# A change to a kernel

A Trainium2 kernel in raw Bass. Each change is traced through the code before it is run; then its result is given, and at the end why.

## The inputs

From the reference program:

~~~python
D_MODEL = 1024
BATCH = 1
SEQ = 1024
DEPTH = 1
CHUNK = 64
Q_BLOCK = 128
HEAD_DIM = D_MODEL // 16
NEG_INF = -1e30
H_A = 4
H_IDX = 4
D_IDX = HEAD_DIM // 2
TOPK_MAX = 256
H_B = 4
CONV_K = 4
H_C = 4
N_PREV_CHUNKS = 8
MAX_REL_PAST = 128
N_REL = CHUNK + MAX_REL_PAST
H_D = 4
DQ_D = HEAD_DIM // 2
W_A = H_A * HEAD_DIM
W_B = H_B * HEAD_DIM
W_C = H_C * HEAD_DIM
W_D = H_D * 2 * DQ_D
W_BRANCH = W_A
N_BRANCH = 4
COL_SIZES = (W_A, W_A, W_A, H_IDX * D_IDX, D_IDX, H_IDX,
             W_B, W_B, W_B, H_B, H_B, W_B,
             W_C, W_C, W_C,
             W_D, W_D, W_D)
C_IN = sum(COL_SIZES)
N_GROUPS = 4
EXPERTS_PER_GROUP = 8
N_EXPERTS = N_GROUPS * EXPERTS_PER_GROUP
TOP_K_INNER = 2
F_EXPERT = D_MODEL // 2
MOE_BLOCK = 128
kernel_name = 'hybrid_gated_dsa_mlstm_band_diffattn_hmoe'
_drawn_inputs = setup_inputs
def setup_inputs(seed: int = 0) -> dict:
    key = jax.random.key(seed)
    ks = jax.random.split(key, 24)
    f32 = jnp.float32
    nl = DEPTH
    def nrm(k, shape, scale):
        return jax.random.normal(k, shape, f32) * scale
    return {
        'x': nrm(ks[0], (BATCH, SEQ, D_MODEL), 1.0),
        'norm_mix_g': 1.0 + nrm(ks[1], (nl, D_MODEL), 0.01),
        'w_in': nrm(ks[2], (nl, D_MODEL, C_IN), D_MODEL ** -0.5),
        'conv_w': nrm(ks[3], (nl, CONV_K, 2 * W_B), CONV_K ** -0.5),
        'conv_b': nrm(ks[4], (nl, 2 * W_B), 0.01),
        'mlstm_i_bias': nrm(ks[5], (nl, H_B), 0.1),
        'mlstm_f_bias': jnp.linspace(3.0, 6.0, H_B, dtype=f32)[None, :] + nrm(ks[6], (nl, H_B), 0.1),
        'mlstm_norm_g': 1.0 + nrm(ks[7], (nl, W_B), 0.01),
        'relpos_bias': nrm(ks[8], (nl, H_C, N_REL), 0.1),
        'diff_lambda': nrm(ks[9], (nl, 4, DQ_D), 0.1),
        'diff_norm_g': 1.0 + nrm(ks[10], (nl, W_D), 0.01),
        'w_branch': nrm(ks[11], (nl, N_BRANCH, W_BRANCH, D_MODEL), W_BRANCH ** -0.5),
        'w_gate': nrm(ks[12], (nl, D_MODEL, N_BRANCH * D_MODEL), D_MODEL ** -0.5),
        'w_out': nrm(ks[13], (nl, D_MODEL, D_MODEL), (N_BRANCH * D_MODEL) ** -0.5),
        'norm_ffn_g': 1.0 + nrm(ks[14], (nl, D_MODEL), 0.01),
        'router_group_w': nrm(ks[15], (nl, D_MODEL, N_GROUPS), D_MODEL ** -0.5),
        'router_group_b': nrm(ks[16], (nl, N_GROUPS), 0.01),
        'router_expert_w': nrm(ks[17], (nl, D_MODEL, N_EXPERTS), D_MODEL ** -0.5),
        'router_expert_b': nrm(ks[18], (nl, N_EXPERTS), 0.01),
        'expert_w1': nrm(ks[19], (nl, N_EXPERTS, D_MODEL, F_EXPERT), D_MODEL ** -0.5),
        'expert_w3': nrm(ks[20], (nl, N_EXPERTS, D_MODEL, F_EXPERT), D_MODEL ** -0.5),
        'expert_w2': nrm(ks[21], (nl, N_EXPERTS, F_EXPERT, D_MODEL), F_EXPERT ** -0.5),
        'final_norm_g': 1.0 + nrm(ks[22], (D_MODEL,), 0.01),
    }
def setup_inputs(seed=0):
    import zlib
    import numpy as np
    out = dict(_drawn_inputs(seed))
    spreads = {}
    factors = {'norm_mix_g': 2.824,
     'conv_b': 27.349,
     'mlstm_i_bias': 64.0,
     'mlstm_norm_g': 45.869,
     'relpos_bias': 8.0,
     'diff_lambda': 4.0,
     'diff_norm_g': 27.688,
     'router_group_b': 31.801,
     'router_expert_b': 11.526,
     'final_norm_g': 31.862,
     'norm_ffn_g': 5.579}
    for name, (base, spread) in spreads.items():
        noise = np.random.default_rng([zlib.crc32(name.encode()), seed]).standard_normal(out[name].shape)
        drawn = base * np.exp(spread * noise) if base else spread * noise
        out[name] = jnp.asarray(drawn.astype(out[name].dtype))
    for name, factor in factors.items():
        out[name] = (out[name] * factor).astype(out[name].dtype)
    return out
~~~

## The kernel

This version passes the check below. Parts that the changes do not touch are left out, as marked.

~~~python
from contextlib import ExitStack
from functools import partial
import concourse.bass as bass
from concourse import mybir
F32 = mybir.dt.float32
F32R = mybir.dt.float32r
I32 = mybir.dt.int32
U32 = mybir.dt.uint32
ALU = mybir.AluOpType
ACT = mybir.ActivationFunctionType
AX = mybir.AxisListType
P = 128
SEQ = 1024
DM = 1024
NT = SEQ // P
KC = DM // P
CH = 64
HD = 64
NH = 4
W = NH * HD
DI = 32
# ... lines 22 to 28 left out
NG, EG, NE = 4, 8, 32
FE = 512
FT = FE // P
CAP = 96
# ... lines 33 to 39 stand in the diff
NGT = 4 * KC
# ... lines 41 to 53 left out
def chained(eng, chain):
    sem, count = chain
    def link(ins):
        count[0] += 1
        ins.then_inc(sem, 1)
        eng.wait_ge(sem, count[0])
    return link
def build(nc, a):
    ctx = ExitStack()
    with ctx:
        first = 16512
        ctx.enter_context(nc.sbuf_tensor("sbuf_room", [P, 207 * 256], F32))
        def sb(name, shape, at_kb, dt=F32):
            return nc.alloc_sbuf_tensor_at(name, shape, dt, offset=first + int(at_kb * KB))
        early = []
        def sem(name):
            return nc.alloc_semaphore(name=name)
# ... lines 71 to 73 left out
        def dram(name, shape, dt=F32):
            return nc.dram_tensor(name, shape, dt, kind="Internal").ap()
        s = Shared()
        s.sb, s.sem, s.dram = sb, sem, dram
        s.dve_chain, s.act_chain, s.pool_chain = ((sem(n), [0]) for n in ("dve_chain", "act_chain", "pool_chain"))
        s.psum = ctx.enter_context(nc.psum_tensor("psum", [P, 8, 512], F32))
# ... lines 80 to 128 left out
        s.shifted = dram("shifted", [P, NH, 768])
        s.negm_rows = dram("negm_rows", [NT, NH, P])
# ... lines 131 to 137 stand in the diff
        s.wb = [sb(f"wbr{i}", [P, 4, 2, P], 192 + 4 * i) for i in range(2)]
        s.wb_lo = [sb(f"wb_lo{i}", [P, 4, 2, P], 192 + 4 * i, F32R) for i in range(2)]
        s.wb_hi = [sb(f"wb_hi{i}", [P, 4, 2, P], (200, 172)[i], F32R) for i in range(2)]
        s.sem = early_sem
        project(nc, a, s)
        attend(nc, a, s)
        s.sem = late_sem = s.spare = sem
# ... lines 145 to 150 left out
            return nc.alloc_semaphore(name=name, num=numbers.pop(0))
# ... lines 152 to 161 stand in the diff
        s.ov_f = sb("ov_f", [1, 2, N_OV], 202.5)
        s.ov_i = sb("ov_i", [1, 2, N_OV], 202.75, I32)
# ... lines 164 to 170 left out
        s.a_high, s.a_low, s.a_used = sem("a_high"), sem("a_low"), sem("a_used")
# ... lines 172 to 175 left out
        def load_a(eng, e, j, q, done=None):
            eng.dma_start(s.wa[j][q][:, :, :, :], a["expert_up"][bass.ds(e, 1), q].rearrange("o p c m n -> (o p) c m n")
                          ).then_inc(s.wa_in[j][q] if done is None else done, 16)
        def load_b(eng, e, j, q, done=None):
# ... lines 180 to 182 left out
        s.sem = fresh_sem
        mix(nc, a, s)
        routing = route(nc, a, s)
        s.sem = late_sem
# ... lines 187 to 215 left out
    sb, sem, psum = s.sb, s.sem, s.psum
# ... lines 217 to 226 left out
    rows = [sb(f"rows{i}", [NH, SEQ], 64 + 4 * i) for i in range(4)]
# ... lines 228 to 258 left out
    squared = s.squared
# ... lines 260 to 890 left out
def attend(nc, a, s):
    sb, sem, psum = s.sb, s.sem, s.psum
# ... lines 893 to 897 left out
    zeros = sb("zeros", [CAP, DM], 191.25)
# ... lines 899 to 920 left out
    zeros_ready, zeros_stored, gate_taken = sem("zeros_ready"), sem("zeros_stored"), sem("gate_taken")
# ... lines 922 to 940 left out
    def before(u, of):
        mine = set(of(u))
        return max((v for v in range(u) if mine & set(of(v))), default=None)
# ... lines 944 to 961 left out
    BURST = 3 * KC
# ... lines 963 to 985 left out
    with nc.Block() as block:
        @block.sync
        def _(sp):
            def bring(kind, done):
# ... lines 990 to 993 left out
                dst = s.v1 if kind == "C" else s.v2
# ... lines 995 to 1000 left out
            for k in range(2 * NGT):
# ... lines 1002 to 1005 left out
# ... lines 1006 to 1015 stand in the diff
                for n, at in ((0, 12), (1, 41)):
                    if k == at:
# ... lines 1018 to 1022 left out
                if k == 54:
                    sp.wait_ge(out_normed, 2 * NT)
# ... lines 1025 to 1031 stand in the diff
            for k in range(2):
# ... lines 1033 to 1047 left out
        def _(act):
# ... lines 1049 to 1054 left out
            at, m = [0], [0]
            def copy_group():
# ... lines 1057 to 1059 left out
                if isinstance(what, str):
                    c, t0 = g0 % 2, g0 // 2 * 4
                    dst = k_of[what][:, c, t0 * P:(t0 + 4) * P]
                else:
                    dst = pt[m[0] % 4][:, 0:ng * P]
# ... lines 1065 to 1079 left out
            def scale(u):
# ... lines 1081 to 1431 left out
def mix(nc, a, s):
    sb, sem, psum = s.sb, s.sem, s.psum
# ... lines 1434 to 1438 left out
    NG_IN = 5
    gate = [sb(f"gate{i}", [P, SEQ], (160, 164, 168, 176, 180)[i]) for i in range(NG_IN)]
# ... lines 1441 to 1465 left out
    steps = [(d, m) for d in range(KC) for m in range(4)]
# ... lines 1467 to 1610 left out
def route(nc, a, s):
    sb, sem, psum = s.sb, s.sem, s.psum
# ... lines 1613 to 1616 left out
    ssq, rms = sb("ssq2", [P, NT], 201.5), sb("rms2", [P, NT], 201.5625)
    eps = sb("eps4", [P, 1], 201.625)
    hot_m, hot_c = sb("hot_m", [P, 2, NT, NE], 204.75, F32R), sb("hot_c", [P, 2, NT, CAP], 184, F32R)
# ... lines 1620 to 1632 left out
    hot = sb("r_hot", [P, 2, NT, NE], 178)
# ... lines 1634 to 1639 left out
    zeros = sb("zero_row", [P, DM // P], 177.9375)
# ... lines 1641 to 1643 left out
    out_ready, x2_ready, summed, rooted = sem("out_ready"), sem("x2_ready"), sem("summed4"), sem("rooted")
# ... lines 1645 to 1684 left out
        link = chained(pool, s.pool_chain)
# ... lines 1686 to 1691 left out
        exact = dict(allow_small_or_imprecise_dtypes=True)
# ... lines 1693 to 1716 left out
        late = s.late
# ... lines 1718 to 1756 left out
    def vector(dve):
        link = chained(dve, s.dve_chain)
# ... lines 1759 to 1908 left out
        link(nc.vector.tensor_reduce(out=v[:, 2, :], in_=g_e[:, :, :], axis=AX.X, op=ALU.add))
# ... lines 1910 to 1912 left out
        link(nc.vector.tensor_tensor(s.gates[:, 0, :], v[:, 7, :], v[:, 2, :], ALU.mult))
        link(nc.vector.tensor_tensor(s.gates[:, 1, :], s.gates[:, 0, :], v[:, 6, :], ALU.mult))
# ... lines 1915 to 1920 stand in the diff
            nc.tensor.matmul(at, triu[:, :], both[:, t0:t1, :].rearrange("p t e -> p (t e)"), start=True, stop=False)
            nc.tensor.matmul(at, ones[:, :], cum[:, t0:t1, :].rearrange("p t e -> p (t e)"), start=False,
# ... lines 1923 to 1964 left out
        def first_rows(rows, hots, stop=False, turn=False):
# ... lines 1966 to 2020 left out
        first_rows(h2[(EARLY + 1) % 2], oh_late[1][:, :], stop=True).then_inc(s.x_turned, 1)
# ... lines 2022 to 2025 left out
        def late_tokens():
# ... lines 2027 to 2032 stand in the diff
# ... lines 2033 to 2039 left out
    act_, hid = sb("gl", [CAP, FE], 192), sb("hid", [CAP, FE], 194)
    yo = [sb(f"yo{i}", [CAP, DM], 88 + 4 * i) for i in range(2)]
    idx = [sb(f"idx{i}", [CAP, 1], 200.5 + 0.0625 * i, I32) for i in range(2)]
    MORE = (SEQ - 1) // CAP
    late, asg = s.late, s.asg
    many = sb("l_many", [P, NE, MORE], 197)
    hot2, picked2 = sb("l_hot", [P, 2 * NT, NE], 198.25), sb("l_picked", [P, 2 * NT, NE], 204.75)
    cnt = sb("l_cnt", [P, 3, NE], 201)
# ... lines 2048 to 2053 stand in the diff
    idx_set, idx_seen = sem("idx_set"), sem("idx_seen")
    xT_ready, xT_high, xT_low = sem("xT_ready5"), sem("xT_high"), sem("xT_low")
    s.x_turned, s.rows_set = xT_ready, sem("rows_set")
    a_high, a_low, a_used = s.a_high, s.a_low, s.a_used
    b_high, b_low, b_used = sem("b_high"), sem("b_low"), sem("b_used")
    glu_ready, glu_half, hid_ready = sem("glu_ready"), sem("glu_half"), sem("hid_ready")
    hT_ready, hT_high, hT_low, y_taken = sem("hT_ready"), sem("hT_high"), sem("hT_low"), sem("y_taken")
    y_stored, y_half = s.y_stored, sem("y_half")
    ov = {n: sem("ov_" + n) for n in ("go", "idx", "rows", "weights", "xT", "xT_taken", "up", "glu", "half",
                                      "hid", "hT", "hT_taken", "y", "y_taken", "stored")}
    UP, Y = 4, 6
    def up_bank(i, j):
        return Y if isinstance(i, int) and (i, j) == (0, 0) else UP
    Y_END = 0
    hT_of = {False: (hT_hi, hT_lo), True: (xT_hi[0], xT_lo[0])}
    w_first = sb("w_first", [P, 2048], 88, F32R)
    def hi_a(i, j, q):
        at = w_hi[(6 * j + q) % 4]
        if isinstance(i, int) and (i, j) == (0, 0):
            at = s.w0_hi[q]
        elif isinstance(i, int) and (i, j, q) == (0, 1, 0):
            at = w_first
# ... lines 2076 to 2098 left out
    def y_banks(end=False):
        at = Y_END if end else Y
        return psum[0:CAP, at:at + 2, :]
# ... lines 2102 to 2108 left out
    def x_low_first(dve, r):
        dve.wait_ge(xT_high if r else s.x_half["high"], 1)
        nc.vector.tensor_tensor(half_of(xT_lo[0], r), psum[:, r, 0:4 * CAP], half_of(xT_hi[0], r).bitcast(F32),
                                ALU.subtract).then_inc(xT_low if r else s.x_half["low"], 1)
    s.x_low_first = x_low_first
    def loop(eng, body):
        for j in range(2):
            body(0, j, j == 0, False)
        with eng.Fori(1, NE // 2 - 1) as i:
            for j in range(2):
# ... lines 2119 to 2125 stand in the diff
            if before is not None:
# ... lines 2127 to 2134 stand in the diff
                for q in range(4):
                    sp.wait_ge(a_used, i * 8 + (4 * j - 8 + q + 1))
                    s.load_a(sp, i * 2 + j, j, q)
            if down:
                for q in range(2):
                    sp.wait_ge(b_used, i * 4 + (2 * j - 6 + q + 1))
                    s.load_b(sp, i * 2 + (j - 1), 1 - j, q)
        refill(1, 1, True, True)
        with sp.Fori(2, NE // 2) as i:
# ... lines 2144 to 2152 stand in the diff
            for q in range(4):
                s.load_a(sp, e, 0, q, ov["weights"])
# ... lines 2155 to 2157 left out
    def gpsimd(pool):
        def rows(j, done):
# ... lines 2160 to 2162 left out
        def body(i, j, start, last):
# ... lines 2164 to 2167 left out
            pool.tensor_copy(idx[j][:, :], s.tok_of[:, bass.ds(i * 2 + j, 1)]).then_inc(idx_set, 1)
            pool.wait_ge(idx_set, i * 2 + (j - 1))
# ... lines 2170 to 2179 stand in the diff
            pool.sem_inc(idx_seen, 1)
# ... lines 2181 to 2189 stand in the diff
            w_h = hi_a(i, j, q)
# ... lines 2191 to 2228 left out
        def body(i, j, start, last):
# ... lines 2230 to 2238 left out
            up(i, j, 1)
# ... lines 2240 to 2245 stand in the diff
            if not start:
# ... lines 2247 to 2253 left out
            if last:
# ... lines 2255 to 2260 stand in the diff
            pe.wait_ge(over_ready, 1)
            for q in range(2 * NT):
                ins = nc.tensor.matmul(psum[0:CAP, OVER, 0:N_OV + 1], over_c[:, q, :], over_b[:, q, :],
                                       start=(q == 0), stop=(q == 2 * NT - 1))
            ins.then_inc(over_used, 1)
        def body(b):
            pe.wait_ge(ov["rows"], b * 16 + 16)
            x_transposes(0).then_inc(ov["xT"], 1)
# ... lines 2269 to 2285 left out
    def scalar(act):
# ... lines 2287 to 2294 left out
        def high_b(i, j, q, used, end=False):
# ... lines 2296 to 2298 left out
            dst = hi_end(q) if end else hi_b(j, q)
            nc.scalar.activation(dst.rearrange("p f n -> p (f n)"),
                                 wb[j][q][:, :, :].rearrange("p f n -> p (f n)"), ACT.Copy).then_inc(b_high, 1)
        def x_high(i, j, first):
            act.wait_ge(xT_ready, i * 2 + (j + 1))
# ... lines 2304 to 2323 stand in the diff
            early = isinstance(i, int) and i == 0
            late = isinstance(i, int) and i == NE // 2 - 1
            if start:
# ... lines 2327 to 2330 left out
                nc.scalar.activation(half_of(xT_hi[0], 1), psum[:, 1, 0:4 * CAP], ACT.Copy).then_inc(xT_high, 1)
# ... lines 2332 to 2352 left out
            if not (start or last):
# ... lines 2354 to 2360 stand in the diff
            if late:
                for q in range(2):
                    high_b(i, 1, q, (a_used, i * 8 + 4), True)
            else:
# ... lines 2365 to 2374 stand in the diff
            act.wait_ge(ov["up"], b + 1)
            nc.scalar.activation(act_[:, :], psum[0:CAP, UP, :], ACT.Sigmoid).then_inc(ov["glu"], 1)
            act.wait_ge(ov["hT"], b + 1)
            nc.scalar.activation(h_flat(hT_ov), h_bank(), ACT.Copy).then_inc(ov["hT_taken"], 1)
            act.wait_ge(ov["y"], b + 1)
# ... lines 2380 to 2387 stand in the diff
            nc.vector.tensor_tensor(act_[:, :], psum[0:CAP, at, :], act_[:, :], ALU.mult).then_inc(half, 1)
            dve.wait_ge(half, value)
            return nc.vector.tensor_tensor(hid[:, :], psum[0:CAP, at + 1, :], act_[:, :], ALU.mult)
        def low_a(i, j, q):
            dve.wait_ge(a_high, i * 8 + (4 * j + q + 1))
            nc.vector.tensor_tensor(wa_lo[j][q][:, :, :, :].rearrange("p c m n -> p (c m n)"),
                                    wa[j][q][:, :, :, :].rearrange("p c m n -> p (c m n)"),
                                    hi_a(i, j, q).rearrange("p c m n -> p (c m n)").bitcast(F32),
                                    ALU.subtract).then_inc(a_low, 1)
        def low_b(i, j, q, end=False):
            dve.wait_ge(b_high, i * 4 + (2 * j + q + 1))
            high = hi_end(q) if end else hi_b(j, q)
            nc.vector.tensor_tensor(wb_lo[j][q][:, :, :].rearrange("p f n -> p (f n)"),
                                    wb[j][q][:, :, :].rearrange("p f n -> p (f n)"),
                                    high.rearrange("p f n -> p (f n)").bitcast(F32),
                                    ALU.subtract).then_inc(b_low, 1)
# ... lines 2404 to 2410 stand in the diff
            link(nc.vector.tensor_reduce(out=cnt[:, 0, :], in_=many[:, :, :], axis=AX.X, op=ALU.add))
            link(nc.vector.memset(cnt[:, 1, :], 1.0))
# ... lines 2413 to 2435 stand in the diff
            dve.wait_ge(glu_ready, i * 2 + (j + 1))
# ... lines 2437 to 2445 left out
            dve.wait_ge(hT_high, i * 2 + (j + 1))
# ... lines 2447 to 2454 stand in the diff
                low_b(i, 1, 0, True)
            else:
# ... lines 2457 to 2481 stand in the diff
            wide = [P, 2 * NT, N_OV + 1]
            nc.vector.tensor_tensor(over_b[:, :, :],
                                    late["b"][:, NE:NE + N_OV + 1].unsqueeze(1).to_broadcast(wide),
                                    line(5).unsqueeze(2).to_broadcast(wide), ALU.is_equal).then_inc(over_hot, 1)
            dve.wait_ge(over_hot, 1)
            for k in range(2):
                mine = slice(k * NT, (k + 1) * NT)
                ins = nc.vector.tensor_tensor(over_b[:, mine, :], over_b[:, mine, :].bitcast(F32),
                                              late["tok"][:, :].unsqueeze(2).to_broadcast([P, NT, N_OV + 1]),
                                              ALU.mult)
            ins.then_inc(over_ready, 1)
            dve.wait_ge(over_used, 1)
            nc.vector.tensor_copy(s.tok_of[:, NE:NE + N_OV], psum[0:CAP, OVER, 0:N_OV]).then_inc(over_tok, 1)
# ... lines 2495 to 2531 stand in the diff
            act.wait_ge(summed, t + 1)
            if t:
                act.wait_ge(rooted, t)
            nc.scalar.activation(junk[:, :], s.x2[t][:, :], ACT.Square,
                                 accum_out=ssq[:, t:t + 1]).then_inc(squared, 1)
            act.wait_ge(squared, NT + t + 1)
            nc.scalar.activation(rms[:, t:t + 1], ssq[:, t:t + 1], ACT.Sqrt, bias=eps[:, 0:1],
                                 scale=1.0 / DM).then_inc(rooted, 1)
# ... lines 2540 to 2561 stand in the diff
    w = i["w_in"][0].reshape(KC, P, -1)
    sizes = dict(qa=256, ka=256, va=256, qi=128, ki=32, wi=4, qb=256, kb=256, vb=256, ib=4, fb=4, ob=256,
                 qc=256, kc=256, vc=256, qd=256, kd=256, vd=256)
    col, at = {}, 0
    for n, z in sizes.items():
        col[n] = w[:, :, at:at + z]
# ... lines 2568 to 2571 left out
    out = {
# ... lines 2573 to 2588 left out
        "expert_up": np.stack([i[n][0].reshape(NE, 4, 2, P, FE) for n in ("expert_w1", "expert_w3")],
                              axis=4).transpose(0, 1, 3, 2, 4, 5),
# ... lines 2591 to 2610 left out
~~~

## The check

Each version is built for the chip and then run in the instruction-level simulator with its race detector on. The run must end, and the outputs must be finite and agree with the reference within bounds. A version can fail by a data race, a semaphore race, a deadlock, NaN or inf, wrong values, a read of memory that it has not written, or a refusal by the build. The simulator fills memory that was never written with NaN and refuses most reads of bytes that still belong to an earlier tile.

## Change 1, to the kernel above

~~~diff
--- before.py
+++ after.py
@@ -33,7 +33,9 @@
 N_OV = (2 * SEQ - NE) // CAP
 EARLY = 6
 ZERO_ROW = EARLY * P
-SLOTS = (NE + N_OV) * CAP
+LATE = 2
+NO_ROW = (NE - LATE) * CAP
+NO_ROW_OV = N_OV * CAP
 KB = 1024
 T_QI, T_KI, T_QB, T_KB, T_QC, T_KC, T_QA, T_KA, T_QD, T_KD = 0, 1, 2, 4, 6, 8, 10, 12, 14, 16
 NTT = 18
@@ -131,7 +133,7 @@
         s.spill = dram("spill", [2, P, 6 * SEQ])
         s.yT_back = dram("yT_back", [2, P, 2, SEQ])
         s.gate_pre = dram("gate_pre", [NGT, P, SEQ])
-        s.ys = dram("ys", [SLOTS, DM])
+        s.ys, s.ys_ov = dram("ys", [NO_ROW + 1, DM]), dram("ys_ov", [NO_ROW_OV + 1, DM])
         s.y_stored = [sem(f"y_stored{i}") for i in range(2)]
         s.x_in = [sem(f"x_in{i}") for i in range(NT)]
         s.squared = sem("squared")
@@ -152,10 +154,15 @@
         s.x2 = [sb(f"x2_{t}", [P, DM], 32 + 4 * t) for t in range(NT)]
         s.gates = sb("gates", [P, 2, NT], 202)
         s.row_of = sb("row_of", [P, 2 * NT], 202.125, I32)
+        s.ov_row = sb("ov_row", [P, 2 * NT], 206.75, I32)
+        s.slot_gate = sb("slot_gate", [CAP, NE], 200.25)
         s.tok_of = sb("tok_of", [CAP, NE + N_OV], 202.25, I32)
         s.totals = sb("totals", [P, NE], 203)
         s.asg = sb("asg", [P, 8, 2, NT], 203.125)
         s.late_ready, s.routed = sem("late_ready"), sem("routed")
+        s.gates_set, s.gates_summed = sem("gates_set"), sem("gates_summed")
+        s.rows_in = [sem(f"rows_in{t}") for t in range(NT)]
+        s.summed = sem("x2_summed")
         s.late = {n: sb("late_" + n, shape, at) for n, shape, at in (
             ("e", [P, NE], 196), ("steps", [P, (SEQ - 1) // CAP], 196.125), ("b", [P, NE + N_OV + 1], 196.25),
             ("c", [P, CAP], 196.5), ("tok", [P, NT], 196.875))}
@@ -1006,10 +1013,13 @@
                 sp.dma_start(s.gate_pre[k // 2, :, (k % 2) * 512:(k % 2 + 1) * 512], gate_out[k % 2][:, :]
                              ).then_inc(gate_stored[k % 2], 16)
                 if k in range(16, 30, 2):
-                    at = NE + (k - 16) // 2 * N_OV // 7
+                    at = (k - 16) // 2 * N_OV // 7
                     sp.wait_ge(zeros_ready, 1)
-                    sp.dma_start(s.ys[at * CAP:(at + N_OV // 7) * CAP, :].rearrange("(b p) n -> p b n", p=CAP),
+                    sp.dma_start(s.ys_ov[at * CAP:(at + N_OV // 7) * CAP, :].rearrange("(b p) n -> p b n", p=CAP),
                                  zeros[:, :].unsqueeze(1).to_broadcast([CAP, N_OV // 7, DM])).then_inc(zeros_stored, 16)
+                if k == 30:
+                    for rows, at in ((s.ys, NO_ROW), (s.ys_ov, NO_ROW_OV)):
+                        sp.dma_start(rows[at:at + 1, :], zeros[0:1, :]).then_inc(zeros_stored, 16)
                 if k == 9:
                     sp.dma_start(bias[:, :, :], bass.AP(s.shifted.tensor, P - 1,
                                                         [[NH * 768 - 1, P], [768, NH], [1, BAND]])).then_inc(bias_in, 16)
@@ -1025,7 +1035,7 @@
                     for n in range(2):
                         sp.dma_start(yT_again[n][:, :, :], s.yT_back[n]).then_inc(mix_in, 16)
                 if k == 56:
-                    sp.wait_ge(zeros_stored, 16 * 7)
+                    sp.wait_ge(zeros_stored, 16 * 9)
                     sp.wait_ge(y_ready, 2)
                     for d in range(2):
                         sp.dma_start(s.wb[d][:, :, :, :], a["w_branch"][d]).then_inc(mix_in, 16)
@@ -1915,6 +1925,10 @@
         numbers(EARLY, NT)
         dve.wait_ge(counted, 1)
         nc.vector.tensor_copy(s.totals[:, :], psum[:, 4, 0:NE]).then_inc(s.routed, 1)
+        for k in range(2):
+            ins = nc.vector.tensor_tensor(hot[:, k, :, :], hot[:, k, :, :],
+                                          s.gates[:, k, :].unsqueeze(2).to_broadcast([P, NT, NE]), ALU.mult)
+        ins.then_inc(s.gates_set, 1)
     def tensor(pe):
         def positions(t0, t1):
             at = psum[:, 7, t0 * NE:t1 * NE]
@@ -2027,6 +2041,14 @@
             pe.wait_ge(hot_ready, 2)
             tokens(EARLY, NT).then_inc(hot_used, 1)
         s.late_tokens = late_tokens
+        def slot_gates():
+            pe.wait_ge(s.gates_set, 1)
+            for k in range(2):
+                for t in range(NT):
+                    ins = nc.tensor.matmul(psum[0:CAP, 3, 0:NE], hot_c[:, k, t, :].bitcast(F32), hot[:, k, t, :],
+                                           start=(k == 0 and t == 0), stop=(k == 1 and t == NT - 1))
+            ins.then_inc(s.gates_summed, 1)
+        s.slot_gates = slot_gates
     return Engines(sync=sync, gpsimd=gpsimd, scalar=scalar, vector=vector, tensor=tensor)
 def experts(nc, a, s):
     sb, sem, psum = s.sb, s.sem, s.psum
@@ -2048,6 +2070,17 @@
     cmpj = sb("l_cmpj", [1, N_OV, NE], 197)
     over_b, over_c = sb("over_b", [P, 2 * NT, N_OV + 1], 0, F32R), sb("over_c", [P, 2 * NT, CAP], 4, F32R)
     OVER = 3
+    gate_slots, iota_set = sem("gate_slots"), sem("iota_set")
+    late_hot, late_low, late_ready = sem("late_hot"), sem("late_low"), sem("late_sums")
+    hotT = [sb(f"hotT{k}", [CAP, SEQ], 112 + 4 * k, F32R) for k in range(LATE)]
+    tok_iota = sb("tok_iota", [CAP, SEQ], 120)
+    tok_f = sb("tok_f", [CAP, LATE], 206.8125)
+    yl_hi = [sb(f"yl_hi{k}", [CAP, DM], 88 + 4 * k, F32R) for k in range(LATE)]
+    yl_lo = [sb(f"yl_lo{k}", [CAP, DM], 160 + 4 * k, F32R) for k in range(LATE)]
+    ov_rows = [sb(f"ov_rows{k}", [P, DM], 128 + 4 * k) for k in range(2)]
+    ov_in, ov_added, ov_listed = [sem(f"ov_in{k}") for k in range(2)], sem("ov_added"), sem("ov_listed")
+    def late_banks(t):
+        return (2, 4, 6, 0)[t % 4]
     ov_set, over_ready, over_used, over_tok = sem("ov_set"), sem("over_ready"), sem("over_used"), sem("over_tok")
     over_hot, ov_table = sem("over_hot"), sem("ov_table")
     table = sb("act_table", [P, 1], 203.875)
@@ -2119,7 +2152,7 @@
                 body(i, j, False, False)
         for j in range(2):
             body(NE // 2 - 1, j, False, j == 1)
-    def overflow(eng, body, before=None):
+    def overflow(eng, body, before=None, then=None):
         eng.wait_ge(ov_set, 1)
         blocks = eng.value_load(s.ov_i[0:1, 1, 0:1], min_val=0, max_val=N_OV)
         with eng.If(blocks > 0):
@@ -2127,8 +2160,15 @@
                 before()
             with eng.Fori(0, N_OV) as b:
                 body(b)
+            if then is not None:
+                then()
     def expert_of(eng, b):
         return eng.value_load(s.ov_i[0:1, 0, bass.ds(b, 1)], min_val=0, max_val=NE - 1)
+    s.fg, s.fg_in = sb("fg", [P, DM], 68), sem("fg_in")
+    def load_final_gain(sp):
+        sp.wait_ge(s.x_turned, NE)
+        sp.dma_start(s.fg[:, :], a["g_final"].partition_broadcast(P)).then_inc(s.fg_in, 16)
+    s.load_final_gain = load_final_gain
     def sync(sp):
         def refill(i, j, up, down):
             if up:
@@ -2144,9 +2184,11 @@
             for j in range(2):
                 refill(i, j, True, True)
         refill(NE // 2, 0, False, True)
+        s.load_final_gain(sp)
         def before():
             sp.wait_ge(ov_table, 1)
             sp.wait_ge(b_used, 2 * NE)
+            sp.wait_ge(late_ready, NT)
         def body(b):
             sp.wait_ge(ov["go"], b + 1)
             e = expert_of(sp, b)
@@ -2170,10 +2212,35 @@
             pool.sem_inc(idx_seen, 1)
             rows(j, xg_in[j])
         loop(pool, body)
+        exact = dict(allow_small_or_imprecise_dtypes=True)
+        pool.wait_ge(a_used, 4 * (NE - 1))
+        pool.iota(tok_iota[:, 0:ZERO_ROW], pattern=[[1, ZERO_ROW]], base=0, channel_multiplier=0, **exact)
+        pool.iota(tok_iota[:, ZERO_ROW:], pattern=[[1, SEQ - ZERO_ROW]], base=ZERO_ROW + 1, channel_multiplier=0,
+                  **exact).then_inc(iota_set, 1)
+        pool.wait_ge(s.rows_set, 1)
+        for j in range(2):
+            pool.wait_ge(y_stored[j], 16 * (NE // 2 - 1))
+        for k in range(2):
+            for t in range(NT):
+                if k:
+                    pool.wait_ge(s.rows_in[t], 16)
+                col = k * NT + t
+                pool.indirect_dma_start(s.x2[t][:, :], None, s.ys,
+                                        bass.IndirectOffsetOnAxis(ap=s.row_of[:, col:col + 1].bitcast(U32), axis=0),
+                                        compute_op=ALU.add).then_inc(s.rows_in[t], 16)
         def before():
             pool.wait_ge(over_tok, 1)
             pool.wait_ge(b_used, 2 * NE)
             pool.sem_inc(ov["go"], 1)
+        def then():
+            pool.wait_ge(ov_listed, 1)
+            for n in range(2 * NT):
+                if n >= 2:
+                    pool.wait_ge(ov_added, n - 1)
+                col = n % 2 * NT + n // 2
+                pool.indirect_dma_start(ov_rows[n % 2][:, :], None, s.ys_ov,
+                                        bass.IndirectOffsetOnAxis(ap=s.ov_row[:, col:col + 1].bitcast(U32), axis=0)
+                                        ).then_inc(ov_in[n % 2], 16)
         def body(b):
             pool.tensor_copy(idx[0][:, :], s.tok_of[:, bass.ds(b + NE, 1)]).then_inc(ov["idx"], 1)
             pool.wait_ge(ov["idx"], b + 1)
@@ -2181,9 +2248,7 @@
             rows(0, ov["rows"])
             pool.wait_ge(ov["stored"], b * 16 + 16)
             pool.sem_inc(ov["go"], 1)
-        overflow(pool, body, before)
-        for j in range(2):
-            pool.wait_ge(y_stored[j], 16 * (NE // 2 + j))
+        overflow(pool, body, before, then)
     def tensor(pe):
         def up(i, j, q):
             pe.wait_ge(a_low, i * 8 + (4 * j + q + 1))
@@ -2240,6 +2305,7 @@
             if start:
                 pe.wait_ge(xT_low, 1)
                 up(i, j, 2)
+                s.slot_gates()
             if not last:
                 pe.wait_ge(xg_in[1 - j], i * 16 + (16 + 16 * j))
                 x_transposes(1 - j).then_inc(xT_ready, 1)
@@ -2255,6 +2321,26 @@
                 down(i, 0, False, (1,))
         loop(pe, body)
         down(NE // 2 - 1, 1, False, end=True)
+        def late(t, k):
+            for h in range(2):
+                if t == 0:
+                    pe.wait_ge(late_low, k + 1 + k * h)
+                for r, y in enumerate((yl_hi[k], yl_lo[k])):
+                    ins = nc.tensor.matmul(psum[:, late_banks(t) + h, :], hotT[k][:, t * P:(t + 1) * P],
+                                           y[:, h * 512:(h + 1) * 512], start=(k == 0 and r == 0),
+                                           stop=(k == LATE - 1 and r == 1))
+            if k == LATE - 1:
+                ins.then_inc(late_ready, 1)
+        pe.wait_ge(late_hot, LATE)
+        late(0, 0)
+        late(1, 0)
+        late(0, 1)
+        late(1, 1)
+        for t in range(2, NT):
+            if t >= 4:
+                pe.wait_ge(s.summed, t - 3)
+            for k in range(LATE):
+                late(t, k)
         def before():
             pe.wait_ge(y_taken, NE - 1)
             pe.wait_ge(y_half, 2)
@@ -2304,20 +2390,26 @@
             if not first:
                 act.wait_ge(a_used, i * 8 + (4 * j - 4))
             nc.scalar.activation(x_flat(xT_hi[j]), x_banks(), ACT.Copy).then_inc(xT_high, 1)
-        def y_end(i):
-            act.wait_ge(y_stored[1], i * 16)
+        def y_late(k):
+            act.wait_ge(y_stored[k], 16 * (NE // 2 - 1))
+            col = NE - LATE + k
+            if k == 0:
+                act.wait_ge(b_used, 2 * (NE - 1))
+                nc.scalar.activation(yl_hi[0][:, :], y_banks().rearrange("p a b -> p (a b)"), ACT.Copy,
+                                     scale=s.slot_gate[:, col:col + 1]).then_inc(y_taken, 1)
+                return
             for h in range(2):
-                act.wait_ge(b_used, i * 4 + 3 + h)
-                half = slice(h * 512, (h + 1) * 512)
-                nc.scalar.activation(yo[1][:, half], y_banks(True)[:, h, :], ACT.Copy).then_inc(y_half, 1)
-                act.wait_ge(y_half, h + 1)
-                act.dma_start(s.ys[(i * 2 + 1) * CAP:(i * 2 + 2) * CAP, half], yo[1][:, half]).then_inc(y_stored[1], 16)
+                act.wait_ge(b_used, 2 * (NE - 1) + 1 + h)
+                nc.scalar.activation(yl_hi[1][:, h * 512:(h + 1) * 512], y_banks(True)[:, h, :], ACT.Copy,
+                                     scale=s.slot_gate[:, col:col + 1]).then_inc(y_half, 1)
         def y_out(i, j, first):
             act.wait_ge(b_used, i * 4 + (2 * j + 2))
             if not first:
                 act.wait_ge(y_stored[j], i * 16)
-            nc.scalar.activation(yo[j][:, :], y_banks().rearrange("p a b -> p (a b)"),
-                                 ACT.Copy).then_inc(y_taken, 1)
+            else:
+                act.wait_ge(gate_slots, 1)
+            nc.scalar.activation(yo[j][:, :], y_banks().rearrange("p a b -> p (a b)"), ACT.Copy,
+                                 scale=s.slot_gate[:, bass.ds(i * 2 + j, 1)]).then_inc(y_taken, 1)
             act.wait_ge(y_taken, i * 2 + (j + 1))
             act.dma_start(s.ys[bass.ds((i * 2 + j) * CAP, CAP), :], yo[j][:, :]).then_inc(y_stored[j], 16)
         def body(i, j, start, last):
@@ -2354,7 +2446,7 @@
                 act.wait_ge(b_used, i * 4 + 2 * j)
             nc.scalar.activation(h_flat(hT_of[last][0]), h_bank(), ACT.Copy).then_inc(hT_high, 1)
             if last:
-                y_out(i, 0, False)
+                y_late(0)
                 return
             for q in range(2):
                 high_b(i, j, q, (a_used, i * 8 + (4 * j + 4) + q + 1))
@@ -2365,10 +2457,8 @@
                 x_high(i + 1, j, False)
                 high_a(i + 1, j, 0, (a_used, i * 8 + (4 * j + 4 + 3)))
         loop(act, body)
-        y_end(NE // 2 - 1)
-        def before():
-            for j in range(2):
-                act.wait_ge(y_stored[j], 16 * (NE // 2 + j))
+        y_late(1)
+        nc.scalar.activation(table[:, :], s.totals[:, 0:1], ACT.Sqrt)
         def body(b):
             act.wait_ge(ov["xT"], b + 1)
             nc.scalar.activation(x_flat(xT_ov), x_banks(), ACT.Copy).then_inc(ov["xT_taken"], 1)
@@ -2380,8 +2470,10 @@
             nc.scalar.activation(yo[0][:, :], y_banks().rearrange("p a b -> p (a b)"),
                                  ACT.Copy).then_inc(ov["y_taken"], 1)
             act.wait_ge(ov["y_taken"], b + 1)
-            act.dma_start(s.ys[bass.ds((b + NE) * CAP, CAP), :], yo[0][:, :]).then_inc(ov["stored"], 16)
-        overflow(act, body, before)
+            act.dma_start(s.ys_ov[bass.ds(b * CAP, CAP), :], yo[0][:, :]).then_inc(ov["stored"], 16)
+        def then():
+            act.wait_ge(ov_added, 2 * NT)
+        overflow(act, body, then=then)
     def vector(dve):
         x_low = partial(s.x_low, dve)
         def glu(half, value, at=UP):
@@ -2404,7 +2496,16 @@
         link = chained(dve, s.dve_chain)
         def line(r):
             return asg[:, r, :, :].rearrange("p k t -> p (k t)")
-        def blocks_of_experts():
+        def early_rows():
+            link(nc.vector.tensor_scalar(line(3), line(0), float(CAP), None, ALU.is_lt))
+            link(nc.vector.scalar_tensor_tensor(out=line(4), in0=line(1), scalar=float(NE - LATE), in1=line(3),
+                                                op0=ALU.is_lt, op1=ALU.mult))
+            link(nc.vector.scalar_tensor_tensor(out=line(5), in0=line(1), scalar=float(CAP), in1=line(0),
+                                                op0=ALU.mult, op1=ALU.add))
+            link(nc.vector.scalar_tensor_tensor(out=line(5), in0=line(5), scalar=-float(NO_ROW), in1=line(4),
+                                                op0=ALU.add, op1=ALU.mult))
+            nc.vector.tensor_scalar(s.row_of[:, :], line(5), float(NO_ROW), None, ALU.add).then_inc(s.rows_set, 1)
+        def count_blocks():
             dve.wait_ge(s.late_ready, 1)
             link(nc.vector.tensor_tensor(many[:, :, :], s.totals[:, :].unsqueeze(2).to_broadcast([P, NE, MORE]),
                                          late["steps"][:, :].unsqueeze(1).to_broadcast([P, NE, MORE]), ALU.is_gt))
@@ -2413,23 +2514,38 @@
             link(nc.vector.tensor_tensor_scan(cnt[:, 2, :], cnt[:, 1, :], cnt[:, 0, :], 0.0, ALU.mult, ALU.add))
             nc.vector.tensor_copy(s.ov_i[:, 1, :], cnt[0:1, 2, NE - 1:NE].to_broadcast([1, N_OV])
                                   ).then_inc(ov_set, 1)
-            link(nc.vector.tensor_tensor(cnt[:, 0, :], cnt[:, 2, :], cnt[:, 0, :], ALU.subtract))
-            some = many[:, 0:2 * NT, :]
-            link(nc.vector.tensor_tensor(some, line(0).unsqueeze(2).to_broadcast([P, 2 * NT, MORE]),
-                                         late["steps"][:, :].unsqueeze(1).to_broadcast([P, 2 * NT, MORE]),
-                                         ALU.is_ge))
-            link(nc.vector.tensor_reduce(out=line(3), in_=some, axis=AX.X, op=ALU.add))
-            link(nc.vector.scalar_tensor_tensor(out=line(4), in0=line(3), scalar=-float(CAP), in1=line(0),
-                                                op0=ALU.mult, op1=ALU.add))
-            link(nc.vector.tensor_scalar(line(6), line(3), 1.0, None, ALU.min))
-            every = [P, 2 * NT, NE]
-            link(nc.vector.tensor_tensor(hot2[:, :, :], late["e"][:, :].unsqueeze(1).to_broadcast(every),
-                                         line(1).unsqueeze(2).to_broadcast(every), ALU.is_equal))
+        def late_rows():
+            link(nc.vector.tensor_copy(tok_f[:, :], s.tok_of[:, NE - LATE:NE]))
+            dve.wait_ge(iota_set, 1)
+            for k in range(LATE):
+                nc.vector.tensor_scalar(hotT[k][:, :], tok_iota[:, :], tok_f[:, k:k + 1], None, ALU.is_equal
+                                        ).then_inc(late_hot, 1)
+        def late_lows():
+            gate = [s.slot_gate[:, NE - LATE + k:NE - LATE + k + 1] for k in range(LATE)]
+            dve.wait_ge(y_taken, NE - 1)
+            nc.vector.scalar_tensor_tensor(out=yl_lo[0][:, :], in0=y_banks().rearrange("p a b -> p (a b)"),
+                                           scalar=gate[0], in1=yl_hi[0][:, :].bitcast(F32), op0=ALU.mult,
+                                           op1=ALU.subtract).then_inc(late_low, 1)
+            for h in range(2):
+                half = slice(h * 512, (h + 1) * 512)
+                dve.wait_ge(y_half, h + 1)
+                nc.vector.scalar_tensor_tensor(out=yl_lo[1][:, half], in0=y_banks(True)[:, h, :], scalar=gate[1],
+                                               in1=yl_hi[1][:, half].bitcast(F32), op0=ALU.mult,
+                                               op1=ALU.subtract).then_inc(late_low, 1)
+        def late_adds():
+            for t in range(NT):
+                dve.wait_ge(s.rows_in[t], 32)
+                dve.wait_ge(late_ready, t + 1)
+                at = late_banks(t)
+                nc.vector.tensor_tensor(s.x2[t][:, :], psum[:, at:at + 2, :].rearrange("p a b -> p (a b)"),
+                                        s.x2[t][:, :], ALU.add).then_inc(s.summed, 1)
         def body(i, j, start, last):
             end = isinstance(i, int) and i == NE // 2 - 1
             if start:
                 low_a(0, 0, 3)
                 low_a(0, 1, 0)
+                dve.wait_ge(s.gates_summed, 1)
+                nc.vector.tensor_copy(s.slot_gate[:, :], psum[0:CAP, 3, 0:NE]).then_inc(gate_slots, 1)
                 x_low(0, 1)
                 low_a(0, 1, 1)
             ni, nj = (i, 1) if j == 0 else (i + 1, 0)
@@ -2447,8 +2563,9 @@
             nc.vector.tensor_tensor(h_flat(t_lo), h_bank(), h_flat(t_hi).bitcast(F32),
                                     ALU.subtract).then_inc(hT_low, 1)
             if last:
-                blocks_of_experts()
                 return
+            if end:
+                early_rows()
             for q in range(2):
                 low_b(i, j, q)
             if end:
@@ -2457,25 +2574,43 @@
                 x_low(i + 1, j)
                 low_a(i + 1, j, 0)
         loop(dve, body)
-        every = [P, 2 * NT, NE]
-        link(nc.vector.tensor_tensor(picked2[:, :, :], hot2[:, :, :],
-                                     cnt[:, 0, :].unsqueeze(1).to_broadcast(every), ALU.mult))
-        link(nc.vector.tensor_reduce(out=line(2), in_=picked2[:, :, :], axis=AX.X, op=ALU.add))
-        link(nc.vector.scalar_tensor_tensor(out=line(5), in0=line(3), scalar=float(NE - 1), in1=line(2),
-                                            op0=ALU.add, op1=ALU.add))
-        link(nc.vector.tensor_tensor(line(5), line(5), line(1), ALU.subtract))
-        link(nc.vector.tensor_tensor(line(5), line(5), line(6), ALU.mult))
-        link(nc.vector.tensor_tensor(line(5), line(5), line(1), ALU.add))
-        link(nc.vector.scalar_tensor_tensor(out=line(7), in0=line(5), scalar=float(CAP), in1=line(4),
-                                            op0=ALU.mult, op1=ALU.add))
-        nc.vector.tensor_copy(s.row_of[:, :], line(7)).then_inc(s.rows_set, 1)
-        some = [1, N_OV, NE]
-        link(nc.vector.tensor_tensor(cmpj[:, :, :], late["b"][0:1, 0:N_OV].unsqueeze(2).to_broadcast(some),
-                                     cnt[0:1, 2, :].unsqueeze(1).to_broadcast(some), ALU.is_ge))
-        link(nc.vector.tensor_reduce(out=s.ov_f[:, 0, :], in_=cmpj[:, :, :], axis=AX.X, op=ALU.add))
-        link(nc.vector.tensor_scalar(s.ov_f[:, 0, :], s.ov_f[:, 0, :], float(NE - 1), None, ALU.min))
-        nc.vector.tensor_copy(s.ov_i[:, 0, :], s.ov_f[:, 0, :]).then_inc(ov_table, 1)
+        count_blocks()
+        late_rows()
+        late_lows()
+        late_adds()
         def before():
+            link(nc.vector.tensor_tensor(cnt[:, 0, :], cnt[:, 2, :], cnt[:, 0, :], ALU.subtract))
+            some = many[:, 0:2 * NT, :]
+            link(nc.vector.tensor_tensor(some, line(0).unsqueeze(2).to_broadcast([P, 2 * NT, MORE]),
+                                         late["steps"][:, :].unsqueeze(1).to_broadcast([P, 2 * NT, MORE]),
+                                         ALU.is_ge))
+            link(nc.vector.tensor_reduce(out=line(3), in_=some, axis=AX.X, op=ALU.add))
+            link(nc.vector.scalar_tensor_tensor(out=line(4), in0=line(3), scalar=-float(CAP), in1=line(0),
+                                                op0=ALU.mult, op1=ALU.add))
+            link(nc.vector.tensor_scalar(line(6), line(3), 1.0, None, ALU.min))
+            every = [P, 2 * NT, NE]
+            link(nc.vector.tensor_tensor(hot2[:, :, :], late["e"][:, :].unsqueeze(1).to_broadcast(every),
+                                         line(1).unsqueeze(2).to_broadcast(every), ALU.is_equal))
+            link(nc.vector.tensor_tensor(picked2[:, :, :], hot2[:, :, :],
+                                         cnt[:, 0, :].unsqueeze(1).to_broadcast(every), ALU.mult))
+            link(nc.vector.tensor_reduce(out=line(2), in_=picked2[:, :, :], axis=AX.X, op=ALU.add))
+            link(nc.vector.scalar_tensor_tensor(out=line(2), in0=line(3), scalar=-1.0, in1=line(2),
+                                                op0=ALU.add, op1=ALU.add))
+            link(nc.vector.scalar_tensor_tensor(out=line(7), in0=line(2), scalar=float(CAP), in1=line(4),
+                                                op0=ALU.mult, op1=ALU.add))
+            link(nc.vector.scalar_tensor_tensor(out=line(7), in0=line(7), scalar=-float(NO_ROW_OV), in1=line(6),
+                                                op0=ALU.add, op1=ALU.mult))
+            nc.vector.tensor_scalar(s.ov_row[:, :], line(7), float(NO_ROW_OV), None, ALU.add).then_inc(ov_listed, 1)
+            link(nc.vector.scalar_tensor_tensor(out=line(5), in0=line(2), scalar=float(NE), in1=line(1),
+                                                op0=ALU.add, op1=ALU.subtract))
+            link(nc.vector.tensor_tensor(line(5), line(5), line(6), ALU.mult))
+            link(nc.vector.tensor_tensor(line(5), line(5), line(1), ALU.add))
+            some = [1, N_OV, NE]
+            link(nc.vector.tensor_tensor(cmpj[:, :, :], late["b"][0:1, 0:N_OV].unsqueeze(2).to_broadcast(some),
+                                         cnt[0:1, 2, :].unsqueeze(1).to_broadcast(some), ALU.is_ge))
+            link(nc.vector.tensor_reduce(out=s.ov_f[:, 0, :], in_=cmpj[:, :, :], axis=AX.X, op=ALU.add))
+            link(nc.vector.tensor_scalar(s.ov_f[:, 0, :], s.ov_f[:, 0, :], float(NE - 1), None, ALU.min))
+            nc.vector.tensor_copy(s.ov_i[:, 0, :], s.ov_f[:, 0, :]).then_inc(ov_table, 1)
             dve.wait_ge(a_used, 4 * NE)
             nc.vector.tensor_tensor(over_c[:, :, :], late["c"][:, :].unsqueeze(1).to_broadcast([P, 2 * NT, CAP]),
                                     line(4).unsqueeze(2).to_broadcast([P, 2 * NT, CAP]), ALU.is_equal)
@@ -2495,37 +2630,35 @@
         def body(b):
             dve.wait_ge(ov["glu"], b + 1)
             glu(ov["half"], b + 1).then_inc(ov["hid"], 1)
-        overflow(dve, body, before)
+        def then():
+            for n in range(2 * NT):
+                t, k = n // 2, n % 2
+                dve.wait_ge(ov_in[k], 16 * (t + 1))
+                if k:
+                    dve.wait_ge(ov_added, n)
+                nc.vector.scalar_tensor_tensor(out=s.x2[t][:, :], in0=ov_rows[k][:, :],
+                                               scalar=s.gates[:, k, t:t + 1], in1=s.x2[t][:, :], op0=ALU.mult,
+                                               op1=ALU.add).then_inc(ov_added, 1)
+            dve.wait_ge(ov_added, 2 * NT)
+        overflow(dve, body, before, then)
     return Engines(sync=sync, gpsimd=gpsimd, tensor=tensor, scalar=scalar, vector=vector)
 def combine(nc, a, s):
     sb, sem = s.sb, s.sem
-    ya = [sb(f"ya{i}", [P, DM], 96 + 4 * i) for i in range(NT)]
-    yb = [sb(f"yb{i}", [P, DM], 128 + 4 * i) for i in range(NT)]
-    fg = sb("fg", [P, DM], 68)
-    junk = sb("junk6", [P, DM], 164)
+    out = [sb(f"out{i}", [P, DM], 96 + 4 * i) for i in range(NT)]
+    junk = sb("junk6", [P, DM], 168)
     ssq, rms, eps = sb("ssq6", [P, NT], 203.75), sb("rms6", [P, NT], 203.78125), sb("eps6", [P, 1], 203.8125)
-    fg_in, eps_set = sem("fg_in"), sem("eps_set")
-    squared = s.squared
-    y_in = [sem(f"y_in{t}") for t in range(NT)]
+    fg, fg_in, eps_set = s.fg, s.fg_in, sem("eps_set")
+    squared, summed = s.squared, s.summed
     stored = s.x_in
-    summed, rooted, final = sem("summed6"), sem("rooted6"), sem("final")
+    rooted, final = sem("rooted6"), sem("final")
     def sync(sp):
-        sp.wait_ge(s.x_turned, NE)
-        sp.dma_start(fg[:, :], a["g_final"].partition_broadcast(P)).then_inc(fg_in, 16)
         for t in range(NT):
             sp.wait_ge(final, t + 1)
-            sp.dma_start(a["out"][t * P:(t + 1) * P, :], ya[t][:, :]).then_inc(stored[t], 16)
+            sp.dma_start(a["out"][t * P:(t + 1) * P, :], out[t][:, :]).then_inc(stored[t], 16)
         for t in range(NT):
             sp.wait_ge(stored[t], 48)
     def gpsimd(pool):
         pool.memset(eps[:, :], EPS).then_inc(eps_set, 1)
-        pool.wait_ge(s.rows_set, 1)
-        for t in range(NT):
-            for k, dst in enumerate((ya, yb)):
-                col = k * NT + t
-                pool.indirect_dma_start(dst[t][:, :], None, s.ys,
-                                        bass.IndirectOffsetOnAxis(ap=s.row_of[:, col:col + 1].bitcast(U32), axis=0)
-                                        ).then_inc(y_in[t], 16)
     def scalar(act):
         act.wait_ge(eps_set, 1)
         for t in range(NT):
@@ -2540,22 +2673,11 @@
     def vector(dve):
         link = chained(dve, s.dve_chain)
         dve.wait_ge(fg_in, 16)
-        def finish(t):
+        for t in range(NT):
             dve.wait_ge(rooted, t + 1)
             link(nc.vector.reciprocal(rms[:, t:t + 1], rms[:, t:t + 1]))
-            nc.vector.scalar_tensor_tensor(out=ya[t][:, :], in0=s.x2[t][:, :], scalar=rms[:, t:t + 1], in1=fg[:, :],
-                                           op0=ALU.mult, op1=ALU.mult).then_inc(final, 1)
-        for t in range(NT):
-            x2 = s.x2[t][:, :]
-            dve.wait_ge(y_in[t], 32)
-            link(nc.vector.scalar_tensor_tensor(out=x2, in0=ya[t][:, :], scalar=s.gates[:, 0, t:t + 1], in1=x2,
-                                                op0=ALU.mult, op1=ALU.add))
-            link(nc.vector.scalar_tensor_tensor(out=x2, in0=yb[t][:, :], scalar=s.gates[:, 1, t:t + 1], in1=x2,
-                                                op0=ALU.mult, op1=ALU.add))
-            nc.vector.engine_nop().then_inc(summed, 1)
-            if t:
-                finish(t - 1)
-        finish(NT - 1)
+            nc.vector.scalar_tensor_tensor(out=out[t][:, :], in0=s.x2[t][:, :], scalar=rms[:, t:t + 1],
+                                           in1=fg[:, :], op0=ALU.mult, op1=ALU.mult).then_inc(final, 1)
     return Engines(sync=sync, gpsimd=gpsimd, scalar=scalar, vector=vector)
 def laid_out(i):
     import numpy as np
~~~

### Trace

1. Inventory, in diff order.
   - Constants: `LATE`, `NO_ROW` = 30*96 = 2880, `NO_ROW_OV` = 21*96 = 2016.
   - DRAM: `ys` is cut to 2881 rows and `ys_ov` added with 2017.
   - New SBUF: `ov_row` 206.75, `slot_gate` 200.25, and several semaphores.
   - `attend`: the zero stores go to `ys_ov`, with two single-row stores at k == 30.
   - `route`: `hot` is multiplied by the gates, and `slot_gates` is added in bank 3.
   - `experts`: `hotT` 112/116, `tok_iota` 120, `tok_f`, `yl_hi` 88/92, `yl_lo` 160/164, `ov_rows` 128/132, banks (2,4,6,0), and a final gain load in `sync`.
   - Pool: iotas, then accumulating gathers into `s.x2`.
   - PE: `late`. ACT: `y_late` replaces `y_end`. DVE: `early_rows`, `count_blocks`, `late_rows`, `late_lows`, `late_adds`; the table work moves into `before`.
   - `combine`: the gathers and gate sums are removed.

2. Zero rows. k = 16..28 gives 7 stores of 3 blocks, so 21*96 = 2016 rows. The two stores at k = 30 write rows 2880 and 2016. Nine stores give 144, and `wait_ge(zeros_stored, 16 * 9)` matches. `zeros_ready` was waited for on the same queue at k = 16.

3. Space. `hot2` is 16*32*4 = 2048 bytes at 198.25, ending at 200.25, where `slot_gate` begins; its 128 bytes end at 200.375, below `idx` at 200.5. `picked2` ends at 206.75. `ov_row` takes 64 bytes to 206.8125, and `tok_f` takes 8. The room ends at 207 KiB. `cmpj` (2688 bytes from 197) overlaps `hot2`, but is written only after the linked `picked2` product has read it.

4. Gates per slot. The matmul sums `hot_c` (slot one-hot) times `hot` (expert one-hot times gate) over 16 steps, with start on the first only. Both operands are fp32, and the output is 96 x 32 in one bank. Could bank 3 be in use? `OVER = 3` is used only in overflow and the first x halves sit in banks 0 and 1; `h_bank` is not printed. Empty slots sum to 0, hence finite zero rows.

5. Can `hot` or `hot_c` be overwritten before PE reads them? PE runs `up(i, j, 2)`, `s.slot_gates()`, then `x_transposes(1 - j).then_inc(xT_ready, 1)`. DVE waits for `gates_summed` before `x_low(0, 1)` and `low_a(0, 1, 1)`. ACT's `x_high(0, 1)` waits for `xT_ready` 2, behind `slot_gates` in PE order, and the Trainium skill states that matmuls complete in program order. Whether ACT converts quarter (0,1,1) after that stands in omitted lines; DVE's order suggests so. Quarter (0,1,0) goes to `w_first` at 88. Other readers of `hot` in `route` are not printed.

6. Deadlock at the start? DVE's `gates_summed` needs PE past `xT_low` 1, which the later `x_low(0, 1)` cannot supply, since that needs a transpose issued after it. It must come from the earlier second-half subtraction in `x_low_first`. `gates_set` is raised at the end of route's DVE code, before this body. No cycle appears.

7. ACT counts. `y_out` runs for experts 0..29, then `y_late(0)`, giving `y_taken` = 31 = NE-1. Each `y_stored[j]` ends at 15*16 = 240, the number awaited in `y_late` and on Pool. `y_late(0)` waits for `b_used` 62 and `y_late(1)` for 63 and 64; expert 30's old wait was 60+2 and the old end wait 63+h. `yl_hi[k]` lies over `yo[k]`, and its wait for 240 frees it. The first `y_out` waits for `gate_slots`; later ones follow on ACT. The scale is a [96,1] SBUF operand, a form ScalarE takes.

8. Row numbers. `early_rows` gives (e*96+pos-2880)*flag+2880, with flag = pos<96 and e<30. Expert 5, pos 10 gives 490; expert 31 gives 2880, the zero row. Lines 0 and 1 stay intact for overflow. Every fetched row is either stored by its expert or zeroed.

9. Accumulating gathers. The Trainium skill warns that an accumulate loses writes that land between its read and write. Here k = 1 waits for `rows_in[t]` 16, and DVE waits for 32 before adding in place. Issue is from Pool, which accumulation requires, with fp32 on both sides. The loop order k outside, t inside reaches each t once per k. The earlier readers of `x2` in `route` precede `rows_set` only through waits partly omitted, but the norm results feed every expert.

10. The late experts' scatter. `tok_iota` is 0..767, then 769..1024, skipping the zero row 768, the encoding that `ZERO_ROW` gives the rows. `hotT` columns t*128.. thus select token t*128+p. Hi plus lo parts are multiplied by an exact one-hot. `y*gate - hi` on DVE reproduces the scaled ACT value.

11. Banks by hand. t = 0 uses 2,3; t = 1 uses 4,5; t = 2 uses 6,7; t = 3 uses 0,1; t = 4 uses 2,3 after `summed` 1; t = 7 uses 0,1 after `summed` 4. Bank 6/7 data of expert 30 is last read by `late_lows`, which raises `late_low` to 1. `late(0, 1)` waits for 2 then 3, so t = 2 and 3 come after all Y reads. Banks 4,5 were read by the last `glu`, before the last down. Each bank has its own start and stop, and interleaving t = 0 and 1 touches distinct banks. ACT reads bank 1 while DVE reads bank 0 under separate `y_half` values, so no collision arises.

12. Do `hotT` or `tok_iota` damage live weights? Pool waits for `a_used` 124, all ups of expert 30. `hi_end` is also gated on 124, so it may share the freed region, and its address is not printed. The weight quarters are 8 KiB, so two parts starting at 96 would end at 112; that is an inference. `yl_lo` is written after DVE's last `glu`, thus after all ups.

13. Waits after the loop. Pool needs `rows_set` (DVE, body 15,0) and 240s from ACT; DVE needs `iota_set`, issued before those waits; PE needs `late_hot` 2, then `late_low` 1, 2, 3; DVE adds need rows 32 and `late_ready` t+1. For t = 4 PE needs only add 0. The order advances without a cycle.

14. Overflow. SP waits for `late_ready` 8 before reloading weights, so `hotT` and `yl_lo` are no longer read. PE's `OVER` bank waits for `over_ready`, after all adds. `ov_row` is (block*96+offset-2016)*flag+2016. For n = 2, Pool waits for `ov_added` 1, which frees buffer 0; DVE waits for 16*(t+1). Store completion is awaited per block through `ov["stored"]`. ACT waits for `ov_added` 16 before the norm reads `x2`. `fg` at 68 loads before overflow; of the `rows` gathers only `rows(0, ...)` runs there, while the `x_turned` NE wait fits the other buffer, though the addresses are omitted.

15. `combine`. `out` and `junk6` at 168 avoid `yl_lo` (160..168); ACT starts after `summed` 1, DVE writes `out` after every add, and `fg_in` is waited for. The output sums are complete: 30 experts through rows, 2 through matmul, the rest through `ov_rows`.

16. Weighing. No printed line yields a fault. The riskiest new access is `slot_gates` reading `hot` and `hot_c` inside the expert phase, closed by PE order ahead of `xT_ready` 2 and DVE's `gates_summed` wait. Next is the hidden address of `hi_end` against `hotT`. A data race would be the likeliest failure; the forecast is a pass.

Verdict before the run: it passes the check (chance of passing: 75 in 100).

### Result

The version deadlocked.

~~~text
DeadlockException: Deadlock detected!
simulate(): machine quiescent with 17 timeline(s) still parked — deadlock:
  core 0 I-10941: parked on SemWait { wait: SyncWait { sync_type: semaphore, id: 204, ant_name: Some("final"), wait_mode: sem_ge_imm, wait_value: Some(1), wait_reg: None }, receive_overhead_ns: 0 }
  core 0 I-13725: parked on SemWait { wait: SyncWait { sync_type: semaphore, id: 100, ant_name: Some("dve_chain"), wait_mode: sem_ge_imm, wait_value: Some(830), wait_reg: None }, receive_overhead_ns: 7 }
  core 0 I-13761: parked on SemWait { wait: SyncWait { sync_type: semaphore, id: 97, ant_name: Some("barrier_Pool_Activation_PE_DVE_SP_release"), wait_mode: sem_ge_imm, wait_value: Some(1), wait_reg: None }, receive_overhead_ns: 4 }
[cut]
~~~

## Trying a fix

The printed part of the cut message shows one wait for `dve_chain` 830 and one for `final` 1, which is SP's in `combine`. `chained` raises `count[0]` while the code is built, but `dve_chain` rises only when the instruction runs. Change 1 moved the table work into DVE's `before`, inside `eng.If(blocks > 0)`, with 17 `link` calls on `s.dve_chain`. Without overflow they are skipped, yet the next link, likely the `reciprocal` of `combine`, still counts them: 830 is awaited and about 813 reached, so `final` never rises. Lowering the count would let waits pass early when overflow runs. The conditional links need a semaphore and a count of their own, correct on both paths. No other printed `before` or `then` links on a chain.

~~~diff
--- before.py
+++ after.py
@@ -2084,4 +2084,5 @@
     ov_set, over_ready, over_used, over_tok = sem("ov_set"), sem("over_ready"), sem("over_used"), sem("over_tok")
     over_hot, ov_table = sem("over_hot"), sem("ov_table")
+    ov_chain = sem("ov_chain")
     table = sb("act_table", [P, 1], 203.875)
     idx_set, idx_seen = sem("idx_set"), sem("idx_seen")
@@ -2580,4 +2581,5 @@
         late_adds()
         def before():
+            link = chained(dve, (ov_chain, [0]))
             link(nc.vector.tensor_tensor(cnt[:, 0, :], cnt[:, 2, :], cnt[:, 0, :], ALU.subtract))
             some = many[:, 0:2 * NT, :]
~~~

The shared chain then counts only links that always run, so the first link of `combine` can complete and `final` can rise. Inside overflow, `ov_chain` starts at 0 and orders its 17 links once. The new risk is one more semaphore, and the parked id 204 suggests room below 256. The rest of DVE's part of `combine`, where `out` lies on reused space, has not run yet and could hide a race. That is the smaller likelihood. Chance of passing: 87 in 100.

The patched version passed the check.

The pass confirms that DVE now gets past the first link in `combine` and that nothing later there fails the check. The patch cures the fault: `ov_chain` has its own count, used only inside the branch. It adds no order and costs one semaphore. The overflow path with its 17 links was skipped in the failing run and most likely in this one too, so it stays untested, and the patched version was not run on a chip. Moving the table work back ahead of the `If` would also do, but would give up that part of the change.

## Why change 1 failed

The parked wait for `dve_chain` 830 shows that the branch was skipped in that run: had it run, its 17 increments would have met that wait. Before the change this table work was 16 links, 6 in `blocks_of_experts` and 10 after `loop`, all outside the `If`, and the printed `before` had none.

A chip would hang as well: the Trainium skill's page on debugging hangs names an unsatisfiable semaphore wait as a cause.

The trace in hindsight. Step 14 went wrong: it traced overflow only as taken and did not ask what a skipped `If` leaves behind. Step 13 closed with "The order advances without a cycle" but left `dve_chain` out. Step 15 passed `combine` without visiting `link(nc.vector.reciprocal(rms[:, t:t + 1], rms[:, t:t + 1]))`. The hang needs no cycle, only missing increments.

The printed code sufficed: `chained`, `overflow`, the moved links and `link = chained(dve, s.dve_chain)` in `combine` are all shown. Step 1 noted that "the table work moves into `before`", and the trace did not follow its increments.

Step 16's "No printed line yields a fault" was therefore false, and its choice of a data race as the likeliest failure was misplaced too. The counts in step 7 hold, but they cover other semaphores.

To carry over. When instructions that bump a build-time semaphore count move into a runtime `If`, compute the count and the semaphore for the skipped branch, and check the next wait on that semaphore after it, even in a later phase.
